# A change to a kernel

A Trainium2 kernel in raw Bass. Each change is traced through the code before it is run; then its result is given, and at the end why.

## The inputs

From the reference program:

~~~python
D_MODEL = 1024
BATCH = 1
SEQ = 256
DEPTH = 1
DEC_BATCH = 8
DEC_SEQ = 8
PAST_LEN = 1024
PAGE_SIZE = 128
HEAD_DIM = 64
N_FOX_HEADS = 8
N_MOBA_HEADS = 8
FOX_WIDTH = N_FOX_HEADS * HEAD_DIM
MOBA_WIDTH = N_MOBA_HEADS * HEAD_DIM
IN_WIDTH = 3 * FOX_WIDTH + N_FOX_HEADS + 3 * MOBA_WIDTH
FOX_QBLOCK = 128
MOBA_BLOCK = 256
MOBA_TOPK = 3
MOBA_QCHUNK = 16
T5_BUCKETS = 32
T5_MAX_DIST = 128
N_GROUPS = 4
EXPERTS_PER_GROUP = 8
N_EXPERTS = N_GROUPS * EXPERTS_PER_GROUP
TOPK_IN_GROUP = 2
D_EXPERT = D_MODEL // 4
MOE_ROW_BLOCK = 128
RMS_EPS = 1e-6
kernel_name = 'hymba_fox_moba_hmoe_decode_step'
~~~

The reference program's inputs, by name, type and shape:

~~~text
x_prompt: float32 [1, 256, 1024]
x_sample: float32 [8, 8, 1024]
cache_fox_k: float32 [1, 80, 128, 8, 64]
cache_fox_v: float32 [1, 80, 128, 8, 64]
cache_fox_logf: float32 [1, 80, 128, 8]
cache_moba_k: float32 [1, 80, 128, 8, 64]
cache_moba_v: float32 [1, 80, 128, 8, 64]
page_table: int32 [8, 8]
c_prompt: float32 [1, 1024]
c_sample: float32 [8, 1024]
w_ada: float32 [1, 1024, 6144]
b_ada: float32 [1, 6144]
g_attn: float32 [1, 1024]
w_in: float32 [1, 1024, 3080]
b_forget: float32 [1, 8]
g_out_fox: float32 [1, 512]
g_out_moba: float32 [1, 512]
t5_bias: float32 [32, 8]
w_out: float32 [1, 1024, 1024]
g_ffn: float32 [1, 1024]
w_router_group: float32 [1, 1024, 4]
b_router_group: float32 [1, 4]
w_router_expert: float32 [1, 1024, 32]
b_router_expert: float32 [1, 32]
w1: float32 [1, 32, 1024, 256]
w3: float32 [1, 32, 1024, 256]
w2: float32 [1, 32, 256, 1024]
g_final: float32 [1024]
~~~

## The kernel

This version passes the check below. Parts that the changes do not touch are left out, as marked.

~~~python
from contextlib import ExitStack
import numpy as np
import concourse.bass as bass
from concourse import mybir
F32 = mybir.dt.float32
I32 = mybir.dt.int32
U32 = mybir.dt.uint32
ALU = mybir.AluOpType
ACT = mybir.ActivationFunctionType
AX = mybir.AxisListType
P = 128
D = 1024
KC = D // P
NP = 256
NB = 8
NQ = 8
NS = NB * NQ
NT = NP + NS
# ... lines 19 to 25 left out
NSEQ = NB + 1
# ... lines 27 to 29 left out
NE = NG * EPG
# ... lines 31 to 37 left out
MOD_SHIFT1, MOD_SCALE1, MOD_GATE1, MOD_SHIFT2, MOD_SCALE2, MOD_GATE2 = range(6)
CONST = {}
_at = 0
for _n, _w in [("ident", P), ("ones", P), ("pick", P), ("pick_own", P), ("causal", 2 * P), ("before", P),
# ... lines 42 to 54 left out
def make_constants():
# ... lines 56 to 60 left out
    put("ident", k == m)
    put("ones", 1.0)
# ... lines 63 to 96 left out
def trunk_kernel(nc, ins, outs):
# ... lines 98 to 109 left out
    with ExitStack() as ctx:
# ... lines 111 to 126 left out
        hT = xh[:, KC * NT:].rearrange("p (k t) -> p k t", k=KC)
        oT = hT
# ... lines 129 to 141 left out
        ident, ones = const("ident"), const("ones")
        modT = sb("modT", [P, 6 * KC, NSEQ])
# ... lines 144 to 192 left out
        sq = region(14336, KC * NT).rearrange("p (k t) -> p k t", k=KC)
# ... lines 194 to 279 left out
        ps = [ctx.enter_context(nc.psum_tensor(f"ps{i}", [P, 512], F32)) for i in range(8)]
# ... lines 281 to 291 left out
        names = """fin_x fin_scaled v_row pool_set page_in c_exp ada_half ada_row mod_tp head_tp head_ev x_tp
            x_ev_a x_ev_v sq_done ssq_done var_done sqrt_done mod_ev h_done fg_mm fg_v fg_a proj_mm proj_a
# ... lines 294 to 297 left out
            vl hx osq ossq on_done osq_s ossq_s wo_mm wo_done sq2 ssq2 h2_normed h2_prompt r_mm
            lg_ready sel_rdy rank_mm tabs slot idx_mm idx h_out htok_tp htok_ev g2_tp g2_ev sort_tp
            sorted_a sorted_v h_mm h_exp hid hid_tp hid_t y_ev_a y_ev_v y_dma0 y_dma1 ov_in ov_hx ov_h ov_exp
            ov_hid zero_dma fin_sq fin_sqrt fin_v fin_out r_a""".split()
        S = {n: sem(n) for n in names}
# ... lines 303 to 315 left out
        PROJ = ([(True, 2, j * P, j) for j in range(8)]
# ... lines 317 to 320 left out
        def proj_evac(r):
            transposed, _, _, d = PROJ[r]
# ... lines 323 to 347 left out
        OUT_BANK = [4, 5, 6, 7, 2, 3, 4, 5, 6, 7, 2, 3]
        KEY_BANK = [5, 5, 5, 6, 4, 6]
        @block.sync
        def _(sp):
# ... lines 352 to 471 left out
        def _(pool):
# ... lines 473 to 548 left out
            pool.wait_ge(S["ssq2"], 2)
# ... lines 550 to 588 left out
            with pool.If(nov > 0):
# ... lines 590 to 596 left out
                for t, (_, n) in enumerate(TILES):
# ... lines 598 to 608 left out
        def _(act):
# ... lines 610 to 616 left out
            nc.scalar.activation(c_sig, ps[4][:, 0:KC * NSEQ], ACT.Exp, scale=-1.0).then_inc(S["c_exp"], 1)
# ... lines 618 to 630 left out
            act.wait_ge(S["var_done"], 1)
# ... lines 632 to 635 left out
            def proj_round(r):
# ... lines 637 to 642 left out
                dst, src, scale = proj_evac(r)
                nc.scalar.activation(dst, src, ACT.Copy, scale=scale).then_inc(S["proj_a"], 1)
# ... lines 645 to 669 left out
            nc.scalar.activation(ez, az, ACT.Exp, scale=-1.0).then_inc(S["fg_a"], 1)
# ... lines 671 to 707 left out
            def prompt_exp(n):
                act.wait_ge(S["pr_max"], 3 * (n + 1))
                for j in range(2):
                    nc.scalar.activation(pr_p[n % 4][j], pr_p[n % 4][j], ACT.Exp,
                                         bias=pr_m[:, n % 4, j:j + 1], accum_out=pr_l[:, n % 4, j:j + 1]
# ... lines 713 to 724 left out
            def pick(p):
                nc.scalar.activation(pick_b[p % 2], const("pick"), ACT.Copy, scale=const("of_seq")[:, p:p + 1])
                nc.scalar.activation(pick_own_b[p % 2], const("pick_own", NS), ACT.Copy,
                                     scale=const("of_seq_own", NS)[:, p:p + 1]).then_inc(S["pick_set"], 1)
            def turned_keys(p, j0, j1):
                for j in range(j0, j1, 2):
                    act.wait_ge(S["kt_tp"], 16 * p + j + 1)
                    dst, src = key_evac(p, j)
                    nc.scalar.copy(dst, src).then_inc(S["kt_a"], 1)
            def pair_exp(p):
                act.wait_ge(S["bias_set"], p + 1)
                for n in range(4):
                    q, a = n // 2, n % 2
                    nc.scalar.activation(
                        p_nat[:, 512 * q:512 * q + 512].rearrange("p (t a x) -> p a t x", a=2, t=4)[:, a],
                        ps[q][:, 256 * a:256 * a + 256].rearrange("p (t x) -> p t x", t=4), ACT.Exp,
                        bias=bias5[:, n:n + 1], accum_out=sum5[:, n:n + 1])
                nc.scalar.activation(p_nat[:, D:], ps[2][:, 0:NS], ACT.Exp, bias=bias5[:, 4:5],
                                     accum_out=sum5[:, 4:5]).then_inc(S["p_exp"], 1)
            def pair_turned(p):
                for q in range(2):
                    act.wait_ge(S["p_tp"], 3 * p + q + 1)
                    nc.scalar.copy(p_turn[:, q], ps[6 + q][:, :].rearrange("p (t m) -> p t m", t=4)
                                   ).then_inc(S["p_ev"], 1)
                act.wait_ge(S["p_tp"], 3 * p + 3)
                nc.scalar.copy(p_own, ps[4][0:NS, 0:P]).then_inc(S["p_ev"], 1)
            def prompt_squares(g):
                act.wait_ge(S["pr_out"], 8)
                if g:
                    act.wait_ge(S["ossq"], g)
                for j in range(PC):
                    nc.scalar.activation(sq_early[j], oT[:, g * PC + j, 0:NP], ACT.Square).then_inc(S["osq"], 1)
            def prompt_roots():
                for g in range(2):
                    act.wait_ge(S["var_done"], 2 + g)
                    nc.scalar.activation(mr_p[g], mr_p[g], ACT.Sqrt).then_inc(S["sqrt_done"], 1)
            pick(0)
            turned_keys(0, 0, 16)
            pick(1)
            turned_keys(1, 0, 8)
            pair_exp(0)
            turned_keys(1, 8, 16)
            for p in range(NB):
                if 0 < p < NB - 1:
                    turned_keys(p + 1, 0, 16)
                if p < 2:
                    prompt_squares(p)
                if p == 2:
                    prompt_roots()
                pair_turned(p)
                if p + 2 < NB:
                    pick(p + 2)
                if p + 1 < NB:
                    pair_exp(p + 1)
            nc.scalar.activation(root_load, const("ones")[:, 0:1], ACT.Sqrt)
            act.wait_ge(S["o_done"], 4 * NB)
            for g in range(2):
                nc.scalar.activation(sq[:, g * PC:(g + 1) * PC, NP:], oT[:, g * PC:(g + 1) * PC, NP:], ACT.Square
                                     ).then_inc(S["osq_s"], 1)
            for g in range(2):
                act.wait_ge(S["var_done"], 4 + g)
                nc.scalar.activation(mr_s[g], mr_s[g], ACT.Sqrt).then_inc(S["sqrt_done"], 1)
            for r, (k, t0, t1) in enumerate(OUT_ROUNDS):
                act.wait_ge(S["wo_done"], r + 1)
                nc.scalar.activation(sq[:, k, t0:t1], xT[:, k, t0:t1], ACT.Square).then_inc(S["sq2"], 1)
# ... lines 790 to 802 stand in the diff
                nc.scalar.copy(dst, src).then_inc(S["htok_ev"], 1)
                which, t, hf = TOK_ROUNDS[r]
                if (which, hf) == (1, 1):
                    t0, n = TILES[t]
                    act.wait_ge(S["htok_ev"], r + 1)
                    act.dma_start(scr_h[t0:t0 + n, :], h_tok[0:n, t, :]).then_inc(S["h_out"], 16)
            act.wait_ge(S["lg_ready"], 1)
            nc.scalar.activation(gex, gex, ACT.Exp).then_inc(S["r_a"], 1)
            act.wait_ge(S["lg_ready"], 2)
            nc.scalar.activation(tex, tex, ACT.Exp).then_inc(S["r_a"], 1)
            act.wait_ge(S["g2_tp"], 1)
            for hf in range(2):
                nc.scalar.copy(g2_row[:, 512 * hf:512 * hf + 512], ps[hf][0:NSEQ, :]).then_inc(S["g2_ev"], 1)
            act.wait_ge(S["g2_ev"], 2)
            act.dma_start(scr_g, g2_row).then_inc(c_in, 16)
            for j in range(ASSIGN // P):
                act.wait_ge(S["sort_tp"], 2 * j + 1)
                nc.scalar.copy(h_sort[:, 0:4, j * P:(j + 1) * P],
                               ps[4 + 2 * (j % 2)][:, :].rearrange("p (k n) -> p k n", k=4)).then_inc(S["sorted_a"], 1)
            def block_exp(e, par, hidden_full, done):
                act.wait_ge(hidden_full, e + 1)
                nc.scalar.activation(e_sig[:, par, :], ps[par][:, 0:P], ACT.Exp, scale=-1.0).then_inc(done, 1)
            def block_turned(e, par):
                act.wait_ge(S["hid_tp"], e + 1)
                nc.scalar.copy(hid_t[:, par, :, :], ps[6][:, 0:P].rearrange("p (f t) -> p f t", f=FC)
                               ).then_inc(S["hid_t"], 1)
            def block_y_act(par, before, done):
                act.wait_ge(out_mm, done)
                if before is not None:
                    act.wait_ge(S[f"y_dma{par}"], before * 16)
                nc.scalar.copy(y_st[0:BLK, par, :], ps[2 + par][0:BLK, :]).then_inc(S["y_ev_a"], 1)
            def store_overflow(i):
                act.wait_ge(S["y_ev_a"], i + NE + 1)
                act.wait_ge(S["y_ev_v"], i + NE + 1)
                for hf in range(2):
                    act.dma_start(scr_y[bass.ds(i * BLK + ASSIGN, BLK), 512 * hf:512 * hf + 512],
                                  y_st[BLK * hf:BLK * hf + BLK, 0, :]).then_inc(S["y_dma0"], 16)
            act.wait_ge(S["sort_tp"], 2 * NJ)
            block_exp(0, 0, S["h_mm"], S["h_exp"])
            def act_step(e):
                block_exp(e, e % 2, S["h_mm"], S["h_exp"])
                block_turned(e - 1, (e - 1) % 2)
                if e >= 2:
                    block_y_act(e % 2, e // 2 - 1 if e >= 4 else None, e - 1)
            for e in range(1, FIRST):
                act_step(e)
            with act.Fori(0, TURNS) as turn:
                for k in range(HELD):
                    e = turn * HELD + FIRST + k
                    par = (FIRST + k) % 2
                    block_exp(e, par, S["h_mm"], S["h_exp"])
                    block_turned(e - 1, 1 - par)
                    block_y_act(par, turn * (HELD // 2) + (FIRST + k) // 2 - 1, e - 1)
            for e in range(LAST, NE):
                act_step(e)
            block_turned(NE - 1, 1)
            block_y_act(0, NE // 2 - 1, NE - 1)
            act.wait_ge(out_mm, NE)
            nc.scalar.copy(y_last[0:BLK, :], ps[3][0:BLK, :]).then_inc(S["y_ev_a"], 1)
            nov = act.value_load(nov_i[0:1, 0:1], min_val=0, max_val=MAXOV)
            with act.If(nov > 0):
                with act.Fori(0, nov) as i:
                    block_exp(i, 0, S["ov_h"], S["ov_exp"])
# ... lines 866 to 870 left out
            def final_root(i):
# ... lines 872 to 878 left out
                nc.scalar.activation(ss, ss, ACT.Sqrt, scale=1.0 / D, bias=eps_col[0:n, :]).then_inc(S["fin_sqrt"], 1)
            nc.scalar.activation(root_load, const("ones")[:, 0:1], ACT.Sqrt)
# ... lines 881 to 883 left out
        def _(v):
            chain = [0]
            def link(ins):
                chain[0] += 1
                ins.then_inc(S["vl"], 1)
                v.wait_ge(S["vl"], chain[0])
# ... lines 890 to 905 left out
            def inv_rms(dst, src, n):
                ts(dst, src, 1.0 / n, EPS, ALU.mult, ALU.add).then_inc(S["var_done"], 1)
# ... lines 908 to 912 left out
            def modulate_sample(x, m_scale, m_shift):
                sv = x[:, :, NP:].rearrange("p k (b i) -> p k b i", b=NB)
                a = modT[:, m_scale * KC:(m_scale + 1) * KC, :]
                s = modT[:, m_shift * KC:(m_shift + 1) * KC, :]
# ... lines 917 to 921 left out
            link(normed(hT, xT))
            def mod_add(m):
                v.wait_ge(S["mod_tp"], m + 1)
                tt(modT[:, KC * m:KC * m + KC, :].rearrange("p (s h) q -> p h s q", h=2),
# ... lines 926 to 928 left out
            def mod_gain(m, at):
                a = modT[:, m * KC:(m + 1) * KC, :]
# ... lines 931 to 935 left out
            modulate_sample(hT, MOD_SCALE1, MOD_SHIFT1)
            for k in range(KC):
                a, b = [modT[:, m * KC + k, 0:1] for m in (MOD_SCALE1, MOD_SHIFT1)]
                ts(hT[:, k, 0:NP], hT[:, k, 0:NP], a, b, ALU.mult, ALU.add).then_inc(S["h_done"], 1)
# ... lines 940 to 945 left out
            def proj_round(r):
# ... lines 947 to 952 left out
                dst, src, scale = proj_evac(r)
                ts(dst, src, scale, None, ALU.mult).then_inc(S["proj_v"], 1)
# ... lines 955 to 976 left out
            nc.vector.tensor_tensor_scan(f_cum[:, 0:P], const("ones", H), lfT[:, 0:P], 0.0, ALU.mult, ALU.add
                                         ).then_inc(S["f_ready"], 1)
            v.wait_ge(S["f_ready"], 1)
            nc.vector.tensor_tensor_scan(f_cum[:, P:NP], const("ones", H), lfT[:, P:NP], f_cum[:, P - 1:P],
# ... lines 981 to 1028 left out
            mod_gain(MOD_SCALE2, 56)
# ... lines 1030 to 1049 left out
            def prompt_max(n):
# ... lines 1051 to 1055 left out
                bank = ps[2 * (n // 2 % 2) + n % 2]
                for j, (a, b, bias) in enumerate(((0, P, tab0), (P, 3 * P, tab))):
                    nc.vector.tensor_tensor_reduce(pr_p[n % 4][j], bank[:, a:b], bias, 1.0, NEG,
# ... lines 1059 to 1118 left out
                if p:
                    v.wait_ge(S["o_tp"], p)
                ts(o_nat, ps[3][:, 0:2 * P], inv1, None, ALU.mult).then_inc(S["o_set"], 1)
            def pair_output(p):
                v.wait_ge(S["o_tp"], p + 1)
                o = ps[3][:, 2 * P:].rearrange("p (e c g r i) -> p e c g r i", e=2, c=PC, g=2, r=2)
                for g in range(2):
                    for r in range(2):
                        rows = slice(64 * r, 64 * r + 64)
                        nc.vector.tensor_copy(oT[rows, 4 * g:4 * g + 4, NP + NQ * p:NP + NQ * p + NQ],
                                              o[rows, g, :, g, r, :]).then_inc(S["o_done"], 1)
            turned_keys(0)
            pair_bias(0)
            for p in range(NB):
                if p + 1 < NB:
                    turned_keys(p + 1)
                pair_sums(p)
                if p:
                    pair_output(p - 1)
                if p == 3:
                    for g in range(2):
                        v.wait_ge(S["sqrt_done"], 2 + g)
                        link(nc.vector.reciprocal(mr_p[g], mr_p[g]))
                if p == 4:
                    for k in range(KC):
                        stt(oT[:, k, 0:NP], oT[:, k, 0:NP], parT[:, 64 + k:65 + k], mr_p[k // PC], ALU.mult, ALU.mult
                            ).then_inc(S["on_done"], 1)
                if p + 1 < NB:
                    pair_bias(p + 1)
                if p < 2:
                    v.wait_ge(S["ossq"], p + 1)
                    ts(mr_p[p], ps[5][:, 0:NP], 1.0 / W, EPS, ALU.mult, ALU.add).then_inc(S["var_done"], 1)
                pair_scaled(p)
            pair_output(NB - 1)
            for g in range(2):
                v.wait_ge(S["ossq_s"], g + 1)
                ts(mr_s[g], ps[g][:, 0:NS], 1.0 / W, EPS, ALU.mult, ALU.add).then_inc(S["var_done"], 1)
            for g in range(2):
                v.wait_ge(S["sqrt_done"], 4 + g)
                link(nc.vector.reciprocal(mr_s[g], mr_s[g]))
                og = oT[:, g * PC:(g + 1) * PC, NP:]
                link(tt(og, og, mr_s[g].unsqueeze(1).broadcast_to([P, PC, NS]), ALU.mult))
                tt(og, og, parT[:, 64 + g * PC:64 + (g + 1) * PC].unsqueeze(2).broadcast_to([P, PC, NS]), ALU.mult
                   ).then_inc(S["on_done"], 1)
            gate = modT[:, MOD_GATE1 * KC:(MOD_GATE1 + 1) * KC, :]
            so = region(17408, NS)
            def out_round(r):
                m, t0, t1 = OUT_ROUNDS[r]
                v.wait_ge(S["wo_mm"], r + 1)
                bank = ps[OUT_BANK[r]]
                if t1 == NT:
                    link(tt(so.rearrange("p (b i) -> p b i", b=NB),
                            bank[:, NP - t0:NT - t0].rearrange("p (b i) -> p b i", b=NB),
                            gate[:, m, 1:].unsqueeze(2).broadcast_to([P, NB, NQ]), ALU.mult))
                    last = tt(xT[:, m, NP:], xT[:, m, NP:], so, ALU.add)
                if t0 == 0:
                    if t1 == NT:
                        link(last)
                    last = stt(xT[:, m, 0:NP], bank[:, 0:NP], gate[:, m, 0:1], xT[:, m, 0:NP], ALU.mult, ALU.add)
                last.then_inc(S["wo_done"], 1)
                if t1 == NT:
                    v.wait_ge(S["wo_done"], r + 1)
# ... lines 1181 to 1188 stand in the diff
            link(nc.vector.reciprocal(rstd[:, 0:NP], rstd[:, 0:NP]))
            out_round(9)
            out_round(10)
            prompt_h(0, 4)
            out_round(11)
            prompt_h(4, KC)
            v.wait_ge(S["ssq2"], 2)
            ts(rstd[:, NP:], ps[1][:, 0:NS], 1.0 / D, EPS, ALU.mult, ALU.add).then_inc(S["var_done"], 1)
            v.wait_ge(S["sqrt_done"], 7)
            link(nc.vector.reciprocal(rstd[:, NP:], rstd[:, NP:]))
            link(tt(hT[:, :, NP:], xT[:, :, NP:], rstd[:, NP:].unsqueeze(1).broadcast_to([P, KC, NS]), ALU.mult))
            modulate_sample(hT, MOD_SCALE2, MOD_SHIFT2).then_inc(S["h2_normed"], 1)
            link(nc.vector.memset(lg, 0.0))
            link(nc.vector.memset(ones32, 1.0))
            nc.vector.memset(eps_col, EPS)
            v.wait_ge(S["r_mm"], 1)
            for t, (_, n) in enumerate(TILES):
                link(tt(lg[0:n, t, :], ps[1 + t][0:n, 0:36], brow[0:n, :], ALU.add))
            link(nc.vector.tensor_reduce(gmax, lg[:, :, 0:NG], AX.X, ALU.max))
            link(tt(gtop, lg[:, :, 0:NG], gmax.unsqueeze(2).broadcast_to([P, 3, NG]), ALU.is_equal))
            tt(gex, lg[:, :, 0:NG], gmax.unsqueeze(2).broadcast_to([P, 3, NG]), ALU.subtract
               ).then_inc(S["lg_ready"], 1)
            link(stt(gval, gtop, -float(NE), const("iota32")[:, 0:NG].unsqueeze(1).broadcast_to([P, 3, NG]),
                     ALU.mult, ALU.add))
            link(nc.vector.tensor_reduce(gmin, gval, AX.X, ALU.min))
            link(tt(gout, gval, gmin.unsqueeze(2).broadcast_to([P, 3, NG]), ALU.not_equal))
            link(stt(sel_e.rearrange("p t (g e) -> p t g e", g=NG), gout.unsqueeze(3).broadcast_to([P, 3, NG, EPG]),
                     NEG, lg[:, :, NG:].rearrange("p t (g e) -> p t g e", g=NG), ALU.mult, ALU.add))
            for t in range(3):
                link(nc.vector.max(em8[:, t, :], sel_e[:, t, :]))
                link(nc.vector.max_index(ei8[:, t, :], em8[:, t, :], sel_e[:, t, :]))
            tt(tex.unsqueeze(2), em8[:, :, 1:2], em8[:, :, 0:1], ALU.subtract).then_inc(S["lg_ready"], 1)
            link(nc.vector.tensor_copy(ids, ei8[:, :, 0:2].rearrange("p t a -> p a t")))
            link(tt(A.rearrange("p a t n -> p (a t) n"), const("iota32").unsqueeze(1).broadcast_to([P, 6, NE]),
                    ids.rearrange("p a t -> p (a t)").unsqueeze(2).broadcast_to([P, 6, NE]), ALU.is_equal))
            link(nc.vector.memset(A[NS:, :, 2, :], 0.0))
            tt(Asum, A[:, 0], A[:, 1], ALU.add).then_inc(S["sel_rdy"], 1)
            v.wait_ge(S["rank_mm"], 1)
            rank_ps = ps[2][:, 0:96].rearrange("p (t n) -> p t n", t=3)
            link(nc.vector.tensor_tensor_scan(start, ones32, ps[2][:, 96:128], 0.0, ALU.mult, ALU.add))
            link(tt(start, start, ps[2][:, 96:128], ALU.subtract))
            link(tt(place_m, rank_ps, start.unsqueeze(1).broadcast_to([P, 3, NE]), ALU.add))
            link(stt(tmp6.rearrange("p (a t) n -> p a t n", a=2), A, 1.0 / P,
                     place_m.unsqueeze(1).broadcast_to([P, 2, 3, NE]), ALU.mult, ALU.mult))
            link(nc.vector.tensor_reduce(frac, tmp6, AX.X, ALU.add))
            link(tt(past, frac.unsqueeze(2).broadcast_to([P, 6, NJ + 1]),
                    const("iota32")[:, 0:NJ + 1].unsqueeze(1).broadcast_to([P, 6, NJ + 1]), ALU.is_ge))
            link(nc.vector.tensor_reduce(whole, past, AX.X, ALU.add))
            link(tt(in_tile, past[:, :, 0:NJ], past[:, :, 1:NJ + 1], ALU.subtract))
            link(tt(frac, frac, whole, ALU.subtract))
            v.wait_ge(small_in, 16 * 7)
            tt(tok_in.rearrange("p (a t) j -> p a t j", a=2), in_tile.rearrange("p (a t) j -> p a t j", a=2),
               const("tok_no").unsqueeze(1).unsqueeze(3).broadcast_to([P, 2, 3, NJ]), ALU.mult)
            tt(at_col, back_no.unsqueeze(1).broadcast_to([P, 6, P]),
               frac.unsqueeze(2).broadcast_to([P, 6, P]), ALU.is_equal).then_inc(S["slot"], 1)
            link(nc.vector.tensor_copy(rank, rank_ps))
            link(nc.vector.tensor_copy(cnt, ps[2][:, 96:128]))
            v.wait_ge(S["idx_mm"], 1)
            nc.vector.tensor_copy(row_tok[:], ps[3][:, 0:NJ]).then_inc(S["idx"], 1)
            link(ts(extra, cnt, float(BLK), None, ALU.is_gt))
            for m in range(2, NT // BLK):
                link(stt(extra, cnt, float(BLK * m), extra, ALU.is_gt, ALU.add))
            link(nc.vector.tensor_tensor_scan(ovb, ones32, extra, 0.0, ALU.mult, ALU.add))
# ... lines 1252 to 1374 left out
        def _(pe):
            mm, tp = nc.tensor.matmul, nc.tensor.transpose
            pe.wait_ge(cst_in, 16)
            pe.wait_ge(c_in, 32)
            for k in range(KC):
                last = tp(ps[4][:, k * NSEQ:(k + 1) * NSEQ], c_row[:, k * P:(k + 1) * P],
                          const("ident", NSEQ)[:, 0:NSEQ])
            last.then_inc(S["head_tp"], 1)
            pe.wait_ge(x_in, 32)
            for k in range(KC):
                if k >= 4:
                    pe.wait_ge(S["x_ev_a" if k % 2 == 0 else "x_ev_v"], (k - 4) // 2 + 1)
                for t, (t0, n) in enumerate(TILES):
                    last = tp(ps[k % 4][:, t0:t0 + n], x_tok[0:n, t, k * P:(k + 1) * P], const("ident", n)[:, 0:n])
                last.then_inc(S["x_tp"], 1)
            def sum_squares(bank, src, chunks, sig, base, done, freed=None):
                for j, k in enumerate(chunks):
                    pe.wait_ge(sig, base + k + 1)
                    last = mm(ps[bank][:, 0:NT], ones, src[:, k, :], start=(j == 0), stop=(j == len(chunks) - 1))
# ... lines 1394 to 1396 left out
            def ada_mm(m):
# ... lines 1398 to 1406 left out
                for k in range(KC):
                    if m == 1 and k == 4:
                        pe.wait_ge(ring_in[ADA_SLOT[m]], 16 * ADA_IN[m])
                    for strip in range(4):
                        last = mm(ps[6 + m % 2][32 * strip:32 * strip + NSEQ, 0:256], silu_cT[:, k, :],
                                  wv[:, k, 256 * strip:256 * strip + 256], start=(k == 0), stop=(k == KC - 1))
                last.then_inc(ring_free[ADA_SLOT[m]], 1)
            def ada_tp(m):
# ... lines 1415 to 1423 left out
                for hf in range(2):
                    last = tp(ps[4][:, hf * P:(hf + 1) * P], ada_row[m % 2][:, hf * P:(hf + 1) * P], ident)
                last.then_inc(S["mod_tp"], 1)
            pe.wait_ge(par_in, 16 * 5)
            tp(ps[5][:, 0:72], par_row, const("ident", 72)[:, 0:72]).then_inc(S["head_tp"], 1)
# ... lines 1429 to 1435 left out
            def forget_gate():
                pe.wait_ge(head_in, 16 * 4)
                for k in range(KC):
                    for hf in range(2):
                        last = mm(ps[4][32 * hf:32 * hf + H, 0:NT // 2], wfg[:, k, :],
                                  hT[:, k, hf * NT // 2:(hf + 1) * NT // 2], start=(k == 0), stop=(k == KC - 1))
                last.then_inc(S["fg_mm"], 1)
                mm(ps[7][0:H, 0:REV + FWD], t5[:], dist_oh, start=True, stop=True).then_inc(S["t5_mm"], 1)
            def key_rows(r):
# ... lines 1445 to 1457 left out
                for c in range(PC):
                    last = tp(ps[KEY_BANK[r]][0:n, c * P:(c + 1) * P], qkT[:, 8 * g + 4 + c, t0:t0 + n], ident)
# ... lines 1460 to 1462 left out
            def forget_rows():
                pe.wait_ge(S["f_ready"], 2)
                pe.wait_ge(S["mod_ev"], 3)
                for t, (t0, n) in enumerate(TILES):
                    last = tp(ps[4][0:n, 256 + t * H:256 + (t + 1) * H], lfT[:, t0:t0 + n],
                              const("ident", H)[:, 0:H])
                last.then_inc(S["lf_tp"], 1)
            def page_suffix():
# ... lines 1471 to 1475 left out
                bank = ps[5][:, :].rearrange("p (c t h) -> p c t h", c=16, t=4)
                mm(ps[5][:, :], ident, logf_tb, start=True, stop=False)
                mm(bank, const("suf_lo"), tsum.unsqueeze(2).broadcast_to([P, 16, 4, H]), start=False, stop=False)
                mm(bank, const("suf_page"), tsum.unsqueeze(2).broadcast_to([P, 16, 4, H]), start=False, stop=False)
                mm(bank, ones, later.unsqueeze(2).broadcast_to([P, 16, 4, H]), start=False, stop=True
                   ).then_inc(S["suf_mm"], 1)
            def table_rows():
                pe.wait_ge(S["lf_ev"], 1)
                pe.wait_ge(S["mod_ev"], 5)
                mm(ps[4][0:64, 256:256 + NS], lft_rep,
# ... lines 1486 to 1488 left out
                for q in range(2):
                    for t in range(4):
                        last = tp(ps[5 + 2 * q][0:64, t * P:(t + 1) * P],
                                  suffix[:, 256 * q + 64 * t:256 * q + 64 * t + 64], ident)
                last.then_inc(S["tab_mm"], 1)
            def proj_round(r):
# ... lines 1495 to 1501 left out
                for k in range(KC):
                    if r == 0:
                        pe.wait_ge(S["h_done"], k + 1)
                    if transposed:
                        last = mm(ps[r % 4][:, 0:NT], wv[:, k, col:col + P], hT[:, k, :],
                                  start=(k == 0), stop=(k == KC - 1))
                    elif r in SAMPLE_VALUES:
                        for hf in range(2):
                            last = mm(ps[r % 4][NS * hf:NS * hf + NS, 0:256], hT[:, k, NP:],
                                      wv[:, k, col + 256 * hf:col + 256 * hf + 256],
                                      start=(k == 0), stop=(k == KC - 1))
                    else:
                        t0, n = TILES[d[1]]
                        last = mm(ps[r % 4][0:n, :], hT[:, k, t0:t0 + n], wv[:, k, col:col + W],
# ... lines 1516 to 1554 left out
            def prompt_scores(p):
# ... lines 1556 to 1560 left out
                for q0, q1 in ((0, P), (P, NP)):
                    for r in range(2):
                        rows = slice(64 * r, 64 * r + 64)
                        last = mm(ps[2 * (p % 2) + r][:, q0:q0 + q1], qkT[rows, c, q0:q1], qkT[rows, c + 4, 0:q1],
                                  start=True, stop=True)
                last.then_inc(S["pr_smm"], 1)
            def prompt_transpose(n):
# ... lines 1568 to 1571 left out
                for j, part in enumerate((a, b[:, 0:P], b[:, P:])):
                    last = tp(ps[4 + n % 2][:, j * P:(j + 1) * P], part, ident)
                last.then_inc(S["pr_tp"], 1)
            def prompt_pv(p):
# ... lines 1576 to 1579 left out
                for (q0, q1), t, at in (((0, P), 0, 0), ((P, NP), 0, P), ((P, NP), 1, NP)):
                    for r in range(2):
                        col = (2 * (p % 4) + r) * HD
                        last = mm(o[64 * r:64 * r + 64, q0:q1], v_tok[:, g, t, col:col + HD],
# ... lines 1584 to 1597 left out
            def turn_keys(p):
                for g in range(2):
                    pe.wait_ge(k_in[g], 16 * 2 * (p + 1))
                    kd = slot[0][:, 4096 * g:4096 * g + 4096].rearrange("p (q t n) -> p q t n", q=2, t=4)
                    for k in range(8):
                        c, q = k // 2, k % 2
                        j = 8 * g + k
                        if j == 1 and 2 <= p < 4:
                            pe.wait_ge(S["var_done"], p)
                        if j >= 4:
                            pe.wait_ge(S["kt_v" if j % 2 else "kt_a"], 8 * p + (j - 4) // 2 + 1)
                        for t in range(4):
                            last = tp(ps[4 + k % 4][:, t * P:(t + 1) * P], kd[:, q, t, c * P:(c + 1) * P], ident)
                        last.then_inc(S["kt_tp"], 1)
            def pair_scores(p):
# ... lines 1613 to 1616 left out
                mm(ps[2][:, 0:NS], pk, tab[:, D:], start=True, stop=False)
                mm(ps[2][:, 0:NS], pick_own_b[p % 2], const("own_mask", NS), start=False, stop=False)
                for q in range(2):
                    mm(ps[q][:, :], pk, tab[:, 512 * q:512 * q + 512], start=True, stop=False)
                for g in range(2):
                    pe.wait_ge(S["kt_a"], 8 * p + 4 * g + 4)
                    pe.wait_ge(S["kt_v"], 8 * p + 4 * g + 4)
                    for c in range(PC):
                        mm(ps[2][32 * c:32 * c + 32, 0:NS], q_blk[:, g, p, c, :], k_own[:, PC * g + c, :],
                           start=False, stop=(g == 1))
                    for q in range(2):
                        for c in range(PC):
                            last = mm(ps[q][32 * c:32 * c + 32, :], q_blk[:, g, p, c, :],
                                      kt[g][:, c, 512 * q:512 * q + 512], start=False, stop=(g == 1))
                last.then_inc(S["s_mm"], 1)
            def turn_pair(p):
# ... lines 1633 to 1635 left out
                for q in range(2):
                    for t in range(4):
                        last = tp(ps[6 + q][:, t * P:(t + 1) * P], p_nat[:, 512 * q + P * t:512 * q + P * t + P], ident)
                    last.then_inc(S["p_tp"], 1)
                tp(ps[4][0:NS, 0:P], p_nat[:, D:], ident).then_inc(S["p_tp"], 1)
            def pair_values(p):
# ... lines 1642 to 1645 left out
                for q in range(2):
                    pe.wait_ge(S["p_ev"], 3 * p + q + 1)
                    for t in range(4):
                        for c in range(PC):
                            mm(ps[3][32 * c:32 * c + 32, 0:2 * P].rearrange("p (g n) -> p g n", g=2),
                               p_turn[:, q, t, 32 * c:32 * c + 32], vv[:, q, t, :, c * P:(c + 1) * P],
                               start=(q == 0 and t == 0), stop=False)
                pe.wait_ge(S["p_ev"], 3 * p + 3)
                for c in range(PC):
                    last = mm(ps[3][32 * c:32 * c + 32, 0:2 * P].rearrange("p (g n) -> p g n", g=2),
                              p_own[:, 32 * c:32 * c + 32], v_tok[0:NS, :, 2, c * P:(c + 1) * P],
                              start=False, stop=True)
                last.then_inc(S["v_done"], 1)
            def turn_output(p):
                pe.wait_ge(S["o_set"], p + 1)
                for g in range(2):
                    last = tp(ps[3][:, 2 * P + g * P:2 * P + (g + 1) * P], o_nat[:, g * P:(g + 1) * P], ident)
                last.then_inc(S["o_tp"], 1)
            def prompt_square_sums(g):
                pe.wait_ge(S["osq"], 4 * g + 4)
                for j in range(PC):
                    last = mm(ps[5][:, 0:NP], ones, sq_early[j], start=(j == 0), stop=(j == PC - 1))
                last.then_inc(S["ossq"], 1)
            pe.wait_ge(S["pr_out"], 8)
            pe.wait_ge(S["pick_set"], 1)
            pe.wait_ge(S["tab_rows"], 4)
            mm(ps[2][:, 64:68], pick_b[0], tab_sum, start=True, stop=True).then_inc(S["cb_mm"], 1)
            pe.wait_ge(S["q_set"], 2)
            turn_keys(0)
            pe.wait_ge(S["cb_done"], 1)
            pair_scores(0)
            for p in range(NB):
                if p + 1 < NB:
                    turn_keys(p + 1)
                if p:
                    turn_output(p - 1)
                if p + 1 < NB:
                    pair_scores(p + 1)
                if p < 2:
                    prompt_square_sums(p)
                turn_pair(p)
                pair_values(p)
            turn_output(NB - 1)
            pe.wait_ge(S["wo_in"], 16)
            pe.wait_ge(S["on_done"], KC)
            wv = slot[0].rearrange("p (k e) -> p k e", k=KC)
            def out_round(r):
                m, t0, t1 = OUT_ROUNDS[r]
                if r >= 6:
                    pe.wait_ge(S["wo_done"], r - 5)
                for k in range(KC):
                    last = mm(ps[OUT_BANK[r]][:, 0:t1 - t0], wv[:, k, m * P:(m + 1) * P], oT[:, k, t0:t1],
                              start=(k == 0), stop=(k == KC - 1))
                last.then_inc(S["wo_mm"], 1)
            out_round(0)
            for g in range(2):
                pe.wait_ge(S["osq_s"], g + 1)
                for k in range(g * PC, (g + 1) * PC):
                    last = mm(ps[g][:, 0:NS], ones, sq[:, k, NP:], start=(k % PC == 0), stop=(k % PC == PC - 1))
                last.then_inc(S["ossq_s"], 1)
            for r in range(1, 4):
                out_round(r)
# ... lines 1708 to 1718 stand in the diff
                last = mm(ps[1][:, 0:NS], ones, sq[:, k, NP:], start=(j == 0), stop=(j == KC - 1))
                if j == 0:
                    last.then_inc(S["wo_read"], 1)
            last.then_inc(S["ssq2"], 1)
            def tok_turn(r):
                which, t, hf = TOK_ROUNDS[r]
                src = (xT, hT)[which]
                t0, n = TILES[t]
                if r >= 4:
                    pe.wait_ge(S["htok_ev"], r - 3)
                for c in range(4):
                    last = tp(ps[4 + r % 4][0:n, c * P:(c + 1) * P], src[:, 4 * hf + c, t0:t0 + n], ident)
                last.then_inc(S["htok_tp"], 1)
            pe.wait_ge(S["wo_done"], 12)
            for r in range(4):
                tok_turn(r)
            for k in range(KC):
                pe.wait_ge(S["h2_prompt"], k + 1)
                for t, (t0, n) in enumerate(TILES[0:2]):
                    mm(ps[1 + t][0:n, 0:36], hT[:, k, t0:t0 + n], wr[:, k, :], start=(k == 0), stop=(k == KC - 1))
            pe.wait_ge(S["h2_normed"], KC + 1)
            for k in range(KC):
                last = mm(ps[3][0:NS, 0:36], hT[:, k, NP:], wr[:, k, :], start=(k == 0), stop=(k == KC - 1))
            last.then_inc(S["r_mm"], 1)
            for r in range(4, 12):
                tok_turn(r)
            pe.wait_ge(S["sel_rdy"], 1)
            mm(ps[2][:, 0:96], const("before"), Asum, start=True, stop=False)
            mm(ps[2][:, 32:96], ones, Asum[:, 0:2, :], start=False, stop=False)
            mm(ps[2][:, 64:96], ones, Asum[:, 0, :], start=False, stop=True)
            for t in range(3):
                last = mm(ps[2][:, 96:128], ones, Asum[:, t, :], start=(t == 0), stop=(t == 2))
            last.then_inc(S["rank_mm"], 1)
            gate2 = modT[:, MOD_GATE2 * KC:(MOD_GATE2 + 1) * KC, :]
            for k in range(KC):
# ... lines 1754 to 1763 stand in the diff
                    last = mm(ps[3][BLK * half:BLK * half + BLK, 32:64], at_rank[:, i, :],
                              row_val[:, i // 3, i % 3, :], start=(i == 0), stop=(i == 5))
            last.then_inc(S["idx_mm"], 1)
            def turn_rows(j):
                pe.wait_ge(rows_in[j][0], rows_in[j][1] + 16)
                if j >= 2:
                    pe.wait_ge(S["sorted_a"], j - 1)
                    pe.wait_ge(S["sorted_v"], j - 1)
                for hf in range(2):
                    for k in range(4):
                        last = tp(ps[4 + 2 * (j % 2) + hf][:, k * P:(k + 1) * P],
                                  h_rows[j].rearrange("p (n k) -> p k n", k=KC)[:, 4 * hf + k], ident)
                    last.then_inc(S["sort_tp"], 1)
            def block_hidden(k, par, done):
                w = w13_of[k]
                for c in range(KC):
                    for f in range(FC):
                        o = ps[par][BLK * f:BLK * f + BLK, 0:DE].rearrange("t (a n) -> t a n", a=2)
                        last = mm(o, h_cur[:, par, c, :], w[:, c, f], start=(c == 0), stop=(c == KC - 1))
                last.then_inc(done, 1)
            def block_turn(par):
                tp(ps[6][:, 0:P], hid[:, par, :], ident).then_inc(S["hid_tp"], 1)
            def block_out(k, par, freed):
                for f in range(FC):
                    for hf in range(2):
                        last = mm(ps[2 + par][BLK * hf:BLK * hf + BLK, :], hid_t[:, par, f, :],
                                  w2_rows[k][f][:, 512 * hf:512 * hf + 512], start=(f == 0), stop=(f == FC - 1))
                last.then_inc(freed, 1)
            def step_hidden(e, par, k, used):
                pe.wait_ge(w13_in[k], used * 32)
                pe.wait_ge(S["hx"], e + 1)
                if not (isinstance(e, int) and e < 2):
                    pe.wait_ge(S["hid"], e * 4 - 4)
                block_hidden(k, par, S["h_mm"])
            def step_out(e, par, k, used):
                pe.wait_ge(S["hid_t"], e + 1)
                pe.wait_ge(w2_in[k], used * 16 * W2_PARTS[k])
                if not (isinstance(e, int) and e < 2):
                    pe.wait_ge(S["y_ev_a"], e - 1)
                    pe.wait_ge(S["y_ev_v"], e - 1)
                block_out(k, par, out_mm)
            def step_turn(e, par):
                pe.wait_ge(S["hid"], e * 4 + 4)
                if not (isinstance(e, int) and e < 1):
                    pe.wait_ge(S["hid_t"], e)
                block_turn(par)
            def pe_step(e):
                step_hidden(e, e % 2, *place(e))
                step_turn(e - 1, (e - 1) % 2)
                if e >= 2:
                    step_out(e - 2, e % 2, *place(e - 2))
            for j in range(ASSIGN // P):
                turn_rows(j)
            step_hidden(0, 0, *place(0))
            for e in range(1, FIRST):
                pe_step(e)
            with pe.Fori(0, TURNS) as turn:
                for k in range(HELD):
                    e = turn * HELD + FIRST + k
                    par = (FIRST + k) % 2
                    step_hidden(e, par, *place_in_turn(turn, k))
# ... lines 1825 to 1830 stand in the diff
            step_out(NE - 1, 1, *place(NE - 1))
            pe.wait_ge(S["y_ev_a"], NE)
            pe.wait_ge(S["y_ev_v"], NE)
            nov = pe.value_load(nov_i[0:1, 0:1], min_val=0, max_val=MAXOV)
            with pe.If(nov > 0):
                with pe.Fori(0, nov) as i:
                    pe.wait_ge(S["ov_in"], i * 48 + 48)
                    pe.wait_ge(S["ov_hx"], i + 1)
                    block_hidden(0, 0, S["ov_h"])
                    pe.wait_ge(S["ov_hid"], i * 4 + 4)
                    block_turn(0)
                    pe.wait_ge(S["hid_t"], i + NE + 1)
                    pe.wait_ge(S["y_ev_a"], i + NE)
                    pe.wait_ge(S["y_ev_v"], i + NE)
                    block_out(0, 0, out_mm)
_INS = ['x_prompt', 'x_sample', 'cache_fox_k', 'cache_fox_v', 'cache_fox_logf', 'cache_moba_k', 'cache_moba_v',
        'page_table', 'c_prompt', 'c_sample', 'w_ada', 'b_ada', 'g_attn', 'w_in', 'b_forget', 'g_out_fox',
        'g_out_moba', 't5_bias', 'w_out', 'g_ffn', 'w_router_group', 'b_router_group', 'w_router_expert',
        'b_router_expert', 'w1', 'w3', 'w2', 'g_final']
_CONSTS = [('consts', make_constants), ('dist_onehot', make_distance_onehot), ('seq_onehot', make_sequence_onehot)]
_OUTS = [(1, NP, D), (NB, NQ, D),
         (1, 1, NP, H, HD), (1, 1, NP, H, HD), (1, 1, NP, H), (1, 1, NP, H, HD), (1, 1, NP, H, HD),
         (1, NB, NQ, H, HD), (1, NB, NQ, H, HD), (1, NB, NQ, H), (1, NB, NQ, H, HD), (1, NB, NQ, H, HD)]
def kernel(**inputs):
    import concourse.bacc as bacc
    from concourse.bass_utils import run_bass_kernel_spmd
    arrays = {n: np.ascontiguousarray(inputs[n]) for n in _INS}
    arrays.update({n: make() for n, make in _CONSTS})
    nc = bacc.Bacc("TRN2", target_bir_lowering=False, num_devices=1)
    ins = [nc.dram_tensor(n, a.shape, mybir.dt.from_np(a.dtype), kind="ExternalInput").ap()
           for n, a in arrays.items()]
    outs = [nc.dram_tensor(f"out_{i}", s, F32, kind="ExternalOutput").ap() for i, s in enumerate(_OUTS)]
    trunk_kernel(nc, ins, outs)
    r = run_bass_kernel_spmd(nc, [arrays], core_ids=[0])
    return tuple(r.results[0][f"out_{i}"] for i in range(len(_OUTS)))
~~~

## The check

Each version is built for the chip and then run in the instruction-level simulator with its race detector on. The run must end, and the outputs must be finite and agree with the reference within bounds. A version can fail by a data race, a semaphore race, a deadlock, NaN or inf, wrong values, a read of memory that it has not written, or a refusal by the build. The simulator fills memory that was never written with NaN and refuses most reads of bytes that still belong to an earlier tile. The race detector takes semaphore waits and drains, with what follows from them, as order. Queue order serves between TensorE's matmuls and transposes, except in the row-tile case below; on another engine it does not order a compute instruction's write after an earlier compute instruction's read, whatever the distance. It also counts as data races, when nothing orders them, two engines on one PSUM bank and 32-partition quadrant, reads included; two matmuls from different row tiles of one tiling mode into one bank and quadrant; and two Pool instructions in which different Q7 cores both read or both write the same 16 partitions, the cores being counted from each operand's start partition. A wait on an engine's compute instruction covers its earlier compute instructions. Most reads of SBUF or PSUM bytes last written under another tensor's name are refused, padding included.

## Change 1, to the kernel above

~~~diff
--- before.py
+++ after.py
@@ -790,13 +790,16 @@
                 if r == 8:
                     act.wait_ge(S["var_done"], 6)
                     nc.scalar.activation(rstd[:, 0:NP], rstd[:, 0:NP], ACT.Sqrt).then_inc(S["sqrt_done"], 1)
+            def prompt_modulated(k0, k1):
+                for k in range(k0, k1):
+                    act.wait_ge(S["h2_normed"], k + 1)
+                    a, b = [modT[:, m * KC + k, 0:1] for m in (MOD_SCALE2, MOD_SHIFT2)]
+                    nc.scalar.activation(hT[:, k, 0:NP], hT[:, k, 0:NP], ACT.Identity, scale=a, bias=b
+                                         ).then_inc(S["h2_prompt"], 1)
+            prompt_modulated(0, 2)
             act.wait_ge(S["var_done"], 7)
             nc.scalar.activation(rstd[:, NP:], rstd[:, NP:], ACT.Sqrt).then_inc(S["sqrt_done"], 1)
-            for k in range(KC):
-                act.wait_ge(S["h2_normed"], k + 1)
-                a, b = [modT[:, m * KC + k, 0:1] for m in (MOD_SCALE2, MOD_SHIFT2)]
-                nc.scalar.activation(hT[:, k, 0:NP], hT[:, k, 0:NP], ACT.Identity, scale=a, bias=b
-                                     ).then_inc(S["h2_prompt"], 1)
+            prompt_modulated(2, KC)
             for r in range(12):
                 act.wait_ge(S["htok_tp"], r + 1)
                 dst, src = tok_evac(r)
@@ -1181,8 +1184,17 @@
             def prompt_h(k0, k1):
                 for k in range(k0, k1):
                     tt(hT[:, k, 0:NP], xT[:, k, 0:NP], rstd[:, 0:NP], ALU.mult).then_inc(S["h2_normed"], 1)
+            def add_square(k):
+                v.wait_ge(S["sq2"], k + 1)
+                add = tt(sq[:, 0, 0:NP], sq[:, 0, 0:NP], sq[:, k, 0:NP], ALU.add)
+                if k < KC - 1:
+                    link(add)
+                else:
+                    add.then_inc(S["on_done"], 1)
             for r in range(9):
                 out_round(r)
+                if r >= 2:
+                    add_square(r - 1)
             v.wait_ge(S["ssq2"], 1)
             ts(rstd[:, 0:NP], ps[0][:, 0:NP], 1.0 / D, EPS, ALU.mult, ALU.add).then_inc(S["var_done"], 1)
             v.wait_ge(S["sqrt_done"], 6)
@@ -1708,11 +1720,10 @@
             pe.wait_ge(S["on_done"], KC + 2)
             for r in range(4, 9):
                 out_round(r)
-            for k in range(KC):
-                pe.wait_ge(S["sq2"], k + 1)
-                last = mm(ps[0][:, 0:NP], ones, sq[:, k, 0:NP], start=(k == 0), stop=(k == KC - 1))
-            last.then_inc(S["ssq2"], 1)
-            for r in range(9, 12):
+            out_round(9)
+            pe.wait_ge(S["on_done"], KC + 3)
+            mm(ps[0][:, 0:NP], ones, sq[:, 0, 0:NP], start=True, stop=True).then_inc(S["ssq2"], 1)
+            for r in range(10, 12):
                 out_round(r)
             for j, k in enumerate((4, 5, 6, 7, 0, 1, 2, 3)):
                 pe.wait_ge(S["sq2"], 9 + k if k < 4 else 8)
@@ -1754,10 +1765,15 @@
                 last = tp(ps[k // 4][0:NSEQ, k % 4 * P:(k % 4 + 1) * P], gate2[:, k, :], ident)
             last.then_inc(S["g2_tp"], 1)
             pe.wait_ge(S["g2_ev"], 2)
+            def stay_warm(bank, n):
+                for _ in range(n):
+                    tp(bank[:, 256:256 + P], ident, ident)
+            stay_warm(ps[3], 20)
             pe.wait_ge(S["slot"], 1)
             for i in range(6):
                 last = mm(ps[3][:, 0:NJ], at_col[:, i, :], tok_in[:, i, :], start=(i == 0), stop=(i == 5))
             last.then_inc(S["idx_mm"], 1)
+            stay_warm(ps[3], 36)
             pe.wait_ge(S["slot"], 2)
             for half in range(2):
                 for i in range(6):
@@ -1825,6 +1841,8 @@
                     step_turn(e - 1, 1 - par)
                     step_out(e - 2, par, *place_in_turn(turn, k, 2))
             for e in range(LAST, NE):
+                if e == NE - 1:
+                    stay_warm(ps[7], 14)
                 pe_step(e)
             step_turn(NE - 1, 1)
             step_out(NE - 2, 0, *place(NE - 2))
~~~

### Trace

1. Hunks in order.
- ScalarE, h2: the modulation loop becomes `prompt_modulated(0, 2)`, then the sample root (`var_done` 7), then `prompt_modulated(2, KC)`. It touches hT, rstd and `h2_prompt`.
- VectorE, out rounds: `add_square(k)` is new. It sums sq[:, k, 0:NP] into sq[:, 0, 0:NP], called with k = 1..7 after rounds 2..8. The last call raises `on_done`.
- TensorE, out rounds: eight ones-matmuls into ps[0] become one. It sits after `out_round(9)` and behind `on_done` KC + 3.
- TensorE, routing: `stay_warm(ps[3], 20)` goes before the `slot` 1 wait. `stay_warm(ps[3], 36)` goes between the `idx_mm` increment and the `slot` 2 wait.
- TensorE, experts: `stay_warm(ps[7], 14)` goes before `pe_step(31)`.

2. Can the ScalarE move block? ScalarE reaches `prompt_modulated(0, 2)` after all twelve `sq2` rounds. For k=0 it waits `h2_normed` 1, and for k=1 it waits 2. VectorE raises these in `prompt_h(0, 4)`, after `out_round(10)`, with no wait on anything from ScalarE behind the new place. After `out_round(11)` and `prompt_h(4, KC)`, VectorE waits `ssq2` 2. TensorE raises that once `sq2` is at most 12, which ScalarE has already delivered. VectorE then raises `var_done` 7 and ScalarE takes the root. Nothing circular appears.

3. Are the values and counts kept by that move? The first call handles k=0,1 and the second handles 2..7, so `h2_prompt` still climbs 1..8 in chunk order. The TensorE router waits `h2_prompt` k+1. The sample root touches rstd[:, NP:], while `prompt_h` reads rstd[:, 0:NP], so the columns are disjoint. VectorE's wait `sqrt_done` 7 is still met by the seventh increment.

4. Is `add_square` ordered with the squares? The first trip is r=2, k=1, with wait `sq2` 2. ScalarE has then finished rounds 0 and 1, since a wait covers its earlier instructions, so sq chunks 0 and 1 are written. The middle trip k=4 waits `sq2` 5, and the last trip k=7 waits `sq2` 8. OUT_ROUNDS itself is left out. The removed lines paired `sq2` k+1 with sq[:, k, 0:NP] for all eight k, so the same count serves here. VectorE's own chain is closed for k=1..6 by `link(add)`, which waits `vl`. The last add raises `on_done` after those.

5. Do other accesses meet sq[:, 0, 0:NP]? ScalarE's later rounds 8..11 write the sample columns of chunks 0..3, as the sample wait `9 + k if k < 4 else 8` shows. Those columns are sq[:, k, NP:]. The scratch `so = region(17408, NS)` starts beyond 14336 + 8*320 = 16896. The only TensorE read of the prompt columns is the new single matmul. The adds are SBUF to SBUF in fp32 on 128 partitions, a legal `tensor_tensor`.

6. Does `on_done` count right? Eight increments come at p == 4 and two from the sample groups, which gives KC + 2 = 10. The final `add_square(7)` gives 11 = KC + 3. VectorE alone raises it, and TensorE's waits are KC, KC + 2 and KC + 3 in order. No earlier wait can be met by the new increment in place of another, because it comes last on the same queue.

7. Can the TensorE reorder deadlock? `out_round(9)` waits `wo_done` 4, long met. `on_done` 11 needs VectorE past `out_round(8)` and `sq2` 8. The latter needs ScalarE round 7, gated by `wo_done` 8. ScalarE's r == 8 branch waits `var_done` 6, which VectorE raises after `ssq2` 1. ScalarE delivers `sq2` 8 before reaching that branch, so the chain runs forward. Round 9 uses bank 7, whose earlier round 3 was consumed by `wo_done` 4. The sum over partitions of the summed squares equals the old accumulated total apart from rounding.

8. First `stay_warm(ps[3], 20)`: who reads bank 3 then? The transposes write ps[3][:, 256:384] on 128 partitions, fp32 from fp32 ident, within one 2 KiB bank. The previous reader is VectorE's logits add `ps[1 + t][0:n, 0:36]` at t=2. It precedes `sel_rdy`, and TensorE passed `pe.wait_ge(S["sel_rdy"], 1)`. VectorE's work during these transposes reads ps[2] (`rank_ps`), and ScalarE read ps[0] and ps[1] for g2, covered by `g2_ev` 2. VectorE's next bank 3 read needs `idx_mm`, which lies after this batch. This call is ordered.

9. Second `stay_warm(ps[3], 36)`: is bank 3 free? The preceding line is `last.then_inc(S["idx_mm"], 1)`. VectorE answers with `v.wait_ge(S["idx_mm"], 1)` and `nc.vector.tensor_copy(row_tok[:], ps[3][:, 0:NJ]).then_inc(S["idx"], 1)`. That copy reads bank 3 on all 128 partitions.
The 36 transposes follow the increment on TensorE with no wait in front of them. The next wait, `pe.wait_ge(S["slot"], 2)`, stands after them. Columns 256:384 and 0:NJ are disjoint, but the bank and all four quadrants are shared. The Trainium skill's PSUM page says a TensorE write and a VectorE read of one bank and quadrant collide whatever the addresses, and that the guard must be per bank and quadrant.

10. Could an earlier wait order the two anyway? The copy starts only after `idx_mm`, so it follows the six index matmuls, not the transposes issued later. For the opposite order, TensorE would have to wait on `idx`, on a later VectorE signal, or on a signal that follows from one of them, before the transposes. Its last VectorE wait is `slot` 1, which VectorE raises before the copy. Neither direction exists, so every one of the 36 writes is unordered with the read. Each transpose also clears the bank's written bits, but the six index matmuls have already finished accumulating. The later group starts with `start=(i == 0)`, so the cleared bits do not put its values at stake.

11. `stay_warm(ps[7], 14)` at e=31: the sorted-row transposes were the last visible users of bank 7. The printed expert block uses banks ps[par] (0 and 1), ps[2 + par] (2 and 3) and ps[6]. VectorE's expert lines are left out, so the order after its last bank 7 read is not shown in full. The batch comes before `pe_step(31)`, many signalled steps after the sort.

12. Weighing: the square sum, the added count and the moved ScalarE work hold together. The fault met first is in step 9, where fp32 transposes into bank 3 run beside VectorE's `row_tok` copy with nothing between them. It holds on any schedule, since the detector judges by order and not by timing. The forecast is a data race, as a PSUM bank conflict.

Verdict before the run: it fails with a data race (chance of passing: 3 in 100).

### Result

The version failed with a data race.

~~~text
PsumBankConflict: PSUM bank conflict (core 0): PE WRITE(ps1) and the earlier DVE READ(ps1) both use PSUM bank 1, partitions 0-31, and nothing orders them: the earlier instruction is DVE instruction #511 and engine PE is only synchronized with DVE instructions through #506.
Prior Instruction I-2989 : DVE TensorScalarPtr wait:S[ssq2]>=2 out=[dt.float32@rstd_set+256:[[320, 128], [1, 64]]] in=[dt.float32@ps1_set:[[512, 128], [1, 64]], 0.0009765625, 0.000001] op0=AluOpType.mult reverse0=False op1=AluOpType.add reverse1=False apply_transpose=False is_tensor_scalar_addr=False is_scalar_tensor_tensor=False is_tensor_tensor_scan=False negate_second_output=False  update:S[var_done]++1
Current Instruction I-5842 :  PE Matmult wait:S[h2_prompt]>=1 out=[dt.float32@ps1_set:[[512, 128], [1, 36]]] in=[dt.float32@wr_set:[[288, 128], [1, 36]], dt.float32@xh_set+2560:[[5120, 128], [1, 128]]] start_tensor_calc=True stop_tensor_calc=False tile_size=(128, 128) tile_position=(0, 0) 
~~~

## Trying a fix

TensorE's first router matmul, behind `h2_prompt` 1, writes ps[1] while VectorE's `ts(rstd[:, NP:], ps[1][:, 0:NS], ...)`, DVE #511, may still read it. TensorE is synchronized only through DVE #506. Before the change, ScalarE waited `var_done` 7 ahead of every modulation, so `h2_prompt` 1 implied that read was over. `prompt_modulated(0, 2)` now comes first and needs only `h2_normed`; steps 2 and 3 missed this. TensorE must itself order the read before bank 1 is rewritten. A `var_done` 7 wait before the router loop does so and keeps the early modulation. Step 9 names the same slip in bank 3: `stay_warm(ps[3], 36)` beside the `row_tok` copy. Bank 0 is free there: `sel_rdy` covers its VectorE reads and `g2_ev` 2 ScalarE's.

~~~diff
--- before.py
+++ after.py
@@ -1744,4 +1744,5 @@
             for r in range(4):
                 tok_turn(r)
+            pe.wait_ge(S["var_done"], 7)
             for k in range(KC):
                 pe.wait_ge(S["h2_prompt"], k + 1)
@@ -1774,5 +1775,5 @@
                 last = mm(ps[3][:, 0:NJ], at_col[:, i, :], tok_in[:, i, :], start=(i == 0), stop=(i == 5))
             last.then_inc(S["idx_mm"], 1)
-            stay_warm(ps[3], 36)
+            stay_warm(ps[0], 36)
             pe.wait_ge(S["slot"], 2)
             for half in range(2):
~~~

The seventh `var_done` is raised by the bank 1 read itself, and it needs only `ssq2` 2, which TensorE raises earlier, so the new wait cannot close a cycle. Bank 0 has no printed reader between `g2_ev` 2 and the first expert block, whose matmuls follow on TensorE. The remaining risk is a left-out VectorE read of bank 0 or 7, or a left-out use of the square scratch; both look unlikely, so a pass is expected. Chance of passing: 86 in 100.

The patched version passed the check.

The pass confirms that the first fault is gone. No run reported the bank 3 race, so moving that batch to bank 0 is not proven alone; nothing was run on a chip. The patch cures the fault and keeps the early modulation, but also holds the bank 2 matmuls. "TensorE must itself order the read" is too strong: a ScalarE wait on `var_done` 7 before the first `h2_prompt` increment would too, giving that modulation up.

## Why change 1 failed

The rule is the check's: two engines on one PSUM bank and quadrant need an order, reads included. It decides bank 1 and bank 3 alike. The old ScalarE wait had protected bank 1; for bank 3 no wait was needed before the one on `slot` 2, since no TensorE write stood between `idx_mm` and `slot` 2. The Trainium skill's PSUM page says that such a collision raises an error and spoils reads, so a chip run could be harmed (not run).

The trace in hindsight. The outcome was forecast rightly, but from another race than the one reported. Step 3 decided it: it checked the rstd columns and the counts, but never asked what TensorE's wait on `h2_prompt` had covered through the removed order.

Step 12 is false twice. "The moved ScalarE work hold together": it drops the guard on bank 1. "The fault met first is in step 9": the message names ps1, at a router matmul long before the transposes that follow `idx_mm`.

The bank 3 race of steps 9 and 10 stands in the code, but the failing run does not show it. The patched version removes it by moving the second batch to bank 0.

Steps 4, 5 and 11 leaned partly on left-out lines. The patched version passes with `add_square`, `stay_warm(ps[3], 20)` and `stay_warm(ps[7], 14)` unchanged, which bears them and step 8 out.

To carry over. When work that raises a semaphore is moved ahead of a wait on the same engine, list every consumer of that semaphore and check which accesses, PSUM bank reads among them, its wait used to cover through the wait now passed over.
